# A change to a kernel

A Trainium2 kernel in Tile. Each change is traced through the code before it is run; then its result is given, and at the end why.

## The inputs

From the reference program:

~~~python
D_MODEL = 2048
BATCH = 1
SEQ = 256
DEPTH = 2
GRID_W = 64
CTX_LEN = 256
N_MIXERS = 2
N_RET_LAYERS = (DEPTH + 1) // 2
N_ATTN_LAYERS = DEPTH // 2
RET_HEADS = 8
RET_DK = D_MODEL // RET_HEADS
RET_DV = 2 * RET_DK
RET_CHUNK = 128
RET_QK_W = RET_HEADS * RET_DK
RET_V_W = RET_HEADS * RET_DV
RET_IN = 2 * RET_QK_W + 2 * RET_V_W
ATTN_HEADS = 16
ATTN_KV_HEADS = 4
ATTN_HEAD_DIM = D_MODEL // ATTN_HEADS
ATTN_GROUP = ATTN_HEADS // ATTN_KV_HEADS
WINDOW = 128
ATTN_BLOCK = 128
ATTN_Q_W = ATTN_HEADS * ATTN_HEAD_DIM
ATTN_KV_W = ATTN_KV_HEADS * ATTN_HEAD_DIM
ATTN_IN = 2 * ATTN_Q_W + 2 * ATTN_KV_W
ROPE_BASE = 10000.0
EPS = 1e-6
NEG_INF = -1e30
kernel_name = 'hybrid_retention_swa_prefix_dit'
_drawn_inputs = setup_inputs
def setup_inputs(seed: int = 0) -> dict:
    key = jax.random.key(seed)
    ks = jax.random.split(key, 20)
    f32 = jnp.float32
    def nrm(k, shape, s):
        return jax.random.normal(k, shape, f32) * s
    e = 5.0 + jnp.arange(RET_HEADS, dtype=f32)
    gamma_logit = jnp.log1p(-jnp.exp2(-e)) + e * math.log(2.0)
    return {
        'x': nrm(ks[0], (BATCH, SEQ, D_MODEL), 1.0),
        'c': nrm(ks[1], (BATCH, D_MODEL), 1.0),
        'ctx': nrm(ks[2], (BATCH, CTX_LEN, D_MODEL), 1.0),
        'c_ctx': nrm(ks[3], (D_MODEL,), 1.0),
        'norm_gain': 1.0 + nrm(ks[4], (DEPTH, D_MODEL), 0.1),
        'ada_w': nrm(ks[5], (DEPTH, D_MODEL, 3 * D_MODEL), 0.5 * D_MODEL ** -0.5),
        'ada_b': nrm(ks[6], (DEPTH, 3 * D_MODEL), 0.01),
        'ret_w_in': nrm(ks[7], (N_RET_LAYERS, D_MODEL, RET_IN), D_MODEL ** -0.5),
        'ret_decay_logit_fwd': gamma_logit[None] + nrm(ks[8], (N_RET_LAYERS, RET_HEADS), 0.1),
        'ret_decay_logit_bwd': gamma_logit[None] + nrm(ks[9], (N_RET_LAYERS, RET_HEADS), 0.1),
        'ret_norm_gain': 1.0 + nrm(ks[10], (N_RET_LAYERS, RET_V_W), 0.1),
        'ret_w_out': nrm(ks[11], (N_RET_LAYERS, RET_V_W, D_MODEL), RET_V_W ** -0.5),
        'attn_w_in': nrm(ks[12], (N_ATTN_LAYERS, D_MODEL, ATTN_IN), D_MODEL ** -0.5),
        'attn_q_gain': 1.0 + nrm(ks[13], (N_ATTN_LAYERS, ATTN_HEAD_DIM), 0.1),
        'attn_k_gain': 1.0 + nrm(ks[14], (N_ATTN_LAYERS, ATTN_HEAD_DIM), 0.1),
        'attn_sink': nrm(ks[15], (N_ATTN_LAYERS, ATTN_HEADS), 0.5),
        'attn_w_out': nrm(ks[16], (N_ATTN_LAYERS, ATTN_Q_W, D_MODEL), ATTN_Q_W ** -0.5),
    }
def setup_inputs(seed=0):
    import zlib
    import numpy as np
    out = dict(_drawn_inputs(seed))
    spreads = {}
    factors = {'ada_b': 5.403,
     'ret_norm_gain': 2.837,
     'attn_q_gain': 8.0,
     'attn_k_gain': 8.0,
     'attn_sink': 8.0}
    for name, (base, spread) in spreads.items():
        noise = np.random.default_rng([zlib.crc32(name.encode()), seed]).standard_normal(out[name].shape)
        drawn = base * np.exp(spread * noise) if base else spread * noise
        out[name] = __import__('jax').numpy.asarray(drawn.astype(out[name].dtype))
    for name, factor in factors.items():
        out[name] = (out[name] * factor).astype(out[name].dtype)
    return out
~~~

## The kernel

This version passes the check below. Parts that the changes do not touch are left out, as marked.

~~~python
import math
from contextlib import ExitStack
import numpy as np
import concourse.bass as bass
import concourse.tile as tile
from concourse import mybir
from concourse.masks import make_identity
from concourse._compat import with_exitstack
F32 = mybir.dt.float32
F32R = mybir.dt.float32r
BF16 = mybir.dt.bfloat16
AF = mybir.ActivationFunctionType
# ... lines 13 to 16 left out
D = 2048
KB = 16
T = 512
L = 256
H = 8
EPS = 1e-6
LOG2E = 1.4426950408889634
# ... lines 24 to 29 stand in the diff
C_MASK = C_EXPN + 64
C_END = C_MASK + 256
V_C = 0
V_NG = V_C + 32
V_AB = V_NG + 32
# ... lines 35 to 42 left out
def backbone(ctx: ExitStack, tc, xT_d, w0_d, wo0_d, w1_d, wo1_d, adaS_d, adaB_d,
             vec_d, cst_d, ropeR_d, ropeA_d, out_d, dbg=None):
    nc = tc.nc
    P = 128
    const = ctx.enter_context(tc.tile_pool(name="const", bufs=1))
    strm = ctx.enter_context(tc.tile_pool(name="strm", bufs=1))
    r1 = ctx.enter_context(tc.tile_pool(name="r1", bufs=1))
    ps_acc = ctx.enter_context(tc.tile_pool(name="ps_acc", bufs=5, space=PSUM))
    ps_m = ctx.enter_context(tc.tile_pool(name="ps_m", bufs=3, space=PSUM))
    dram = ctx.enter_context(tc.tile_pool(name="dram", bufs=1, space=DRAM))
    def acc_tile():
        return ps_acc.tile([P, 512], F32, name="acc", tag="acc")
# ... lines 55 to 70 left out
    sh0 = const.tile([P, KB, 2], F32, name="sh0")
    gs0 = const.tile([P, KB, 2], F32, name="gs0")
    gt0 = const.tile([P, KB, 2], F32, name="gt0")
    sh1 = const.tile([P, KB, 2], F32, name="sh1")
    gs1 = const.tile([P, KB, 2], F32, name="gs1")
    gt1 = const.tile([P, KB, 2], F32, name="gt1")
# ... lines 77 to 91 left out
    def comb(out, a, b, op):
        return nc.vector.tensor_tensor(out=out, in0=a, in1=b, op=op)
    def split(hi, lo, src):
        nc.scalar.copy(hi, src)
        return sub(lo, src, hi)
    last_lo, last_hi, last_wl, last_pe = [None], [None], [None], [None]
    def load_raw(src):
        t = strm.tile([P, 2, 512], F32, name="wraw", tag="wraw", bufs=3)
        nc.sync.dma_start(out=t, in_=src)
        return t
    def load_w(src):
        return split_w(load_raw(src))
    def split_w(raw):
        wh = strm.tile([P, 2, 512], F32R, name="wh", tag="wh", bufs=3)
        wl = strm.tile([P, 2, 512], F32R, name="wl", tag="wl", bufs=3)
        last_hi[0] = nc.scalar.copy(wh, raw).ins
        last_lo[0] = sub(wl, raw, wh).ins
        last_wl[0] = wl
        return wh, wl
    def mm3(ps, a, b, start, stop, skip=False):
        (ah, al), (bh, bl) = a, b
        nc.tensor.matmul(ps, lhsT=ah, rhs=bh, start=start, stop=False, skip_group_check=skip)
        nc.tensor.matmul(ps, lhsT=ah, rhs=bl, start=False, stop=False, skip_group_check=skip)
        return nc.tensor.matmul(ps, lhsT=al, rhs=bh, start=False, stop=stop, skip_group_check=skip).ins
    def gemm_ws(w_d, chunk, nkp, moving, n, hook=None, pre=None, tail=1):
        accs = [acc_tile()[:, :n] for _ in range(4)]
        w = {}
        for kp in range(nkp):
# ... lines 120 to 137 left out
    def gemm_ws2(w_d, chunk, nkp, s, hook=None, pre=None, tail=1):
        accs = [acc_tile() for _ in range(4)]
        w = {}
        for kp in range(nkp):
            if pre is not None:
                pre(kp)
            w[kp] = load_w(w_d[chunk, kp])
            if nkp - tail <= kp < nkp - 1:
                continue
            kps = [kp] if kp < nkp - 1 else list(range(nkp - tail, nkp))
            def passes(js_, lo):
                for j in js_:
                    js = slice(j * P, (j + 1) * P)
                    for kb in [2 * k + k2 for k in kps for k2 in range(2)]:
                        wk = w[kb // 2][lo][:, kb % 2, js]
                        if lo:
                            nc.tensor.matmul(accs[j][:, 0:L], lhsT=wk, rhs=h1(kb, s)[:, 0],
                                             start=False, stop=(kb == 2 * nkp - 1))
                        else:
                            nc.tensor.matmul(accs[j], lhsT=wk, rhs=h1(kb, s).rearrange("p a t -> p (a t)"),
                                             start=(kb == 0), stop=False)
            for js_ in ([range(4)] if kp < nkp - 1 else [[j] for j in range(4)]):
                for lo in range(2):
                    passes(js_, lo)
            if hook is not None:
                hook()
        return accs
    def gemm_ts(w_d, chunk, nkp, stat, ntok, hook=None, pre=None):
        accs = [acc_tile() for _ in range(ntok)]
        for kp in range(nkp):
            if pre is not None:
                pre(kp)
            wh, wl = load_w(w_d[chunk, kp])
            for t in range(ntok):
                for k2 in range(2):
                    kb = 2 * kp + k2
                    mm3(accs[t], stat(kb, t), (wh[:, k2, :], wl[:, k2, :]),
                        start=(kb == 0), stop=(kb == 2 * nkp - 1))
            if hook is not None:
                hook()
        return accs
# ... lines 179 to 183 left out
    def h1_stat(kb, t):
# ... lines 185 to 199 left out
    def rstd_columns(pool, parts, b0, b1, inv_n):
        n = b1 - b0
        sp = m_tile()
# ... lines 203 to 211 left out
    def token_rstd(pool, parts, blocks=(0, 4), between=None):
# ... lines 213 to 219 left out
    def modulate(t, kb, sh, dst, kinds=(0, 1)):
# ... lines 221 to 227 left out
    def scaled(t, src, kb, gs, rB, kinds=(0, 1)):
# ... lines 229 to 232 left out
    def ada_mod(kind, layer, k0, nk, src, sh, gs, gt, ntk=2):
        b = ab[:, layer, kind, k0:k0 + nk].unsqueeze(2).to_broadcast([P, nk, ntk])
        dst = {0: sh, 1: gs, 2: gt}[kind][:, k0:k0 + nk, 0:ntk]
        nc.vector.tensor_tensor(out=dst, in0=src, in1=b, op=ALU.add)
        if kind == 1:
            g = ng[:, layer, k0:k0 + nk].unsqueeze(2).to_broadcast([P, nk, ntk])
            nc.vector.scalar_tensor_tensor(out=dst, in0=dst, scalar=1.0, in1=g,
                                           op0=ALU.add, op1=ALU.mult)
    tasks, missing = [], set()
    def pump(n=1):
        for _ in range(n):
            if tasks and getattr(tasks[0], "need", None) not in missing:
                tasks.pop(0)()
# ... lines 246 to 248 left out
    def sum_jobs():
        todo = [(i, r, q, slice(64 * x, 64 * x + 64)) for i in (2, 3, 0, 1) for r in range(4) for q in range(4)
                for x in range(2)]
        for n in range(len(todo) + 3):
            if n < len(todo):
                i, r, q, x = todo[n]
                with tc.issue_after(last_hi[0]):
                    nc.scalar.dma_start(out=wS_d[i, r, q, x], in_=wo0_d[(*SUMS[i][0], r, q, x)])
            if n >= 3:
                i, r, q, x = todo[n - 3]
                pin = nc.gpsimd.tensor_copy(pin_t, last_wl[0][:, 0, 0:1].bitcast(F32)).ins
                with tc.issue_after(pin):
                    nc.gpsimd.dma_start(out=wS_d[i, r, q, x], in_=wo0_d[(*SUMS[i][1], r, q, x)], accum_op=ALU.add,
                                        max_dma_last_dim=4096)
            yield
    x1_d = dram.tile([KB, P, L], F32, name="x1_d")
    sS_d = dram.tile([4, 4, P, 2, 2, L], F32, name="sS_d")
    v_d = dram.tile([P, 4, 512], F32, name="v_d")
    gamT_d = dram.tile([2, 4, H, P], F32, name="gamT_d")
    crow_d = dram.tile([2, D], F32, name="crow_d")
    pb_cm = tc.tile_pool(name="pb", bufs=1, side="right")
    pb = pb_cm.__enter__()
    def wide(tag, name, bufs=1):
        return pb.tile([P, 512], F32, name=name, tag=tag, bufs=bufs)
    xl = vec[:, V_LGT:V_LGT + 16]
    def sm(nm):
        return pb.tile([P, 16], F32, name=nm, tag=nm)
# ... lines 276 to 282 left out
    def decay_logs(e):
        t, t2, acc = sm("t"), sm("t2"), sm("lacc")
# ... lines 285 to 288 left out
        nc.vector.tensor_scalar(out=acc, in0=t2, scalar1=2.0 / 19, scalar2=None, op0=ALU.mult)
        for k in range(8, -1, -1):
            nc.vector.scalar_tensor_tensor(out=acc, in0=acc, scalar=2.0 / (2 * k + 1), in1=t2 if k else t,
                                           op0=ALU.add, op1=ALU.mult)
        nc.vector.scalar_tensor_tensor(out=acc, in0=xl, scalar=0.0, in1=acc, op0=ALU.min, op1=ALU.subtract)
        nc.vector.tensor_scalar(out=lg2, in0=acc, scalar1=LOG2E, scalar2=None, op0=ALU.mult)
    def decay_tables():
        expn = cst[:, C_EXPN:C_EXPN + 64].rearrange("p (a b) -> p a b", a=8)
        for dr in range(2):
            nc.vector.tensor_tensor(
                out=gam16[:, 4 * dr:4 * dr + 4, :], in0=expn[:, 4 * dr:4 * dr + 4, :],
                in1=lg2[:, 8 * dr:8 * dr + 8].unsqueeze(1).to_broadcast([P, 4, 8]), op=ALU.mult)
        nc.gpsimd.tensor_tensor(out=gam.rearrange("p a b -> p (a b)"), in0=two.to_broadcast([P, 64]),
                                in1=gam16.rearrange("p a b -> p (a b)"), op=ALU.pow)
        nc.gpsimd.tensor_tensor(out=gam16.rearrange("p a b -> p (a b)"), in0=gam.rearrange("p a b -> p (a b)"),
                                in1=sixt.to_broadcast([P, 64]), op=ALU.mult)
    with tc.tile_pool(name="pa", bufs=1) as pa:
        x01 = pa.tile([P, 2, T], F32, name="x01")
        xp = [x01] + [r1.tile([P, 2, T], F32, name="xp", tag=f"hl{k}") for k in range(1, 8)]
# ... lines 308 to 314 stand in the diff
        ab1 = const.tile([P, KB], F32, name="ab1")
        nc.vector.tensor_scalar(out=ab1, in0=ab[:, 0, 1, :], scalar1=1.0, scalar2=None, op0=ALU.add)
        e = decay_exp()
        pe = [None]
        def after():
            return tc.issue_after(pe[0]) if pe[0] is not None else ExitStack()
        warm = m_tile()
        def keep_warm(src, n=512):
            with after():
                pe[0] = nc.tensor.matmul(warm[:, :n], lhsT=ident, rhs=src[:, :n], start=True, stop=True).ins
        for i in range(9):
            k0, nk = (2 * i, 2) if i < 7 else (i + 7, 1)
            src = xp[k0 // 2][:, k0 % 2:k0 % 2 + nk, :]
            nc.sync.dma_start(out=src, in_=xT_d[:, k0:k0 + nk, :])
            sq = sqb[:, i % 2, :nk, :]
            keep_warm(src[:, 0, :])
            if i == 0:
                nc.scalar.activation(ssq2, src, AF.Square)
                continue
            nc.scalar.activation(sq, src, AF.Square)
# ... lines 335 to 342 left out
        strips, raws = {}, {}
        def strip_load(u, gs_=range(4)):
            kbs = units[u]
            n = 256 * len(kbs)
            for g in gs_:
                t = pa.tile([P, 4, 512], F32, name="araw", tag="araw", bufs=7).rearrange("p j c -> p (j c)")[:, :4 * n]
                src = adaS_d[kbs[0] // 2, g] if n == 512 else adaS0[kbs[0], g]
                nc.sync.dma_start(out=t, in_=src.rearrange("p j c -> p (j c)"))
                raws[u, g] = t.rearrange("p (j c) -> p j c", j=4)
        def strip(u, gs_=range(4)):
            n = 256 * len(units[u])
            for g in gs_:
                if g == 0:
                    strips[u] = m_tile()
                raw = raws.pop((u, g))
# ... lines 358 to 370 left out
        def modulation(u, rB):
# ... lines 372 to 374 left out
            with after():
                for b in range(2 * nb):
                    bs = slice(b * P, (b + 1) * P)
# ... lines 378 to 407 left out
        def part0(kb, passes=range(3)):
# ... lines 409 to 417 left out
        def part1(kbs, js_=range(4)):
            wh, wl = w[1]
            for j in js_:
# ... lines 421 to 427 left out
                if kbs[0] == 0:
                    nc.scalar.copy(g0[:, j, :], ps)
                else:
                    last_lo[0] = nc.vector.tensor_tensor(out=g0[:, j, :], in0=ps, in1=g0[:, j, :],
                                                         op=ALU.add).ins
        strip_load(0)
        raw0 = load_raw(w0_d[0, 0])
# ... lines 435 to 440 left out
        with after():
            bp = token_rstd(pb, [ssq], between=first)
        w[0] = [strm.tile([P, 2, 512], F32R, name=nm, tag=nm, bufs=3) for nm in ("wh", "wl")]
        nc.scalar.copy(w[0][0], raw0)
        strip_copy(0)
# ... lines 446 to 452 stand in the diff
        strip_load(1, [2, 3])
        part0(0)
        strip(1)
        w[1] = split_w(raw1)
        strip_load(2, [0, 1, 2])
        strip_copy(1)
        with tc.issue_after(last_lo[0]):
            decay_logs(e)
        part1([0], [0])
        strip_turn(1, rB)
# ... lines 463 to 465 left out
        raw0 = load_raw(w0_d[0, 1])
        strip(2)
        strip_load(3)
        raw1 = load_raw(w0_d[2, 1])
        w2 = split_w(raw0)
        raw0 = load_raw(w0_d[0, 2])
# ... lines 472 to 519 left out
    top = {}
    def open_top(name):
        top["cm"] = tc.tile_pool(name=name, bufs=1)
# ... lines 523 to 525 left out
    def open_slots(name):
        open_top(name)
        top["h"] = top["pool"].tile([P, 5, T], F32R, name=name + "_h")
        top["l"] = top["pool"].tile([P, 5, T], F32R, name=name + "_l")
    def slot_h(s):
        return r2_h[:, s, :] if s < 11 else top["h"][:, s - 11, :]
    def slot_l(s):
        return r2_l[:, s, :] if s < 11 else top["l"][:, s - 11, :]
# ... lines 534 to 539 left out
    def unit(m, u):
        if (m, u) not in units:
# ... lines 542 to 544 left out
            elif n == "h":
                t = hT_h[:, 2 * i:2 * i + 2, :]
            else:
                t = (r1 if n == "H" else top["pool"]).tile([P, 2, T], F32R, name="bop",
# ... lines 549 to 552 left out
    def raw_tile():
        i = ring[ring_n[0] % len(ring)]
        ring_n[0] += 1
        if i is None:
            return strm.tile([P, 2, 512], F32, name="wraw", tag="wraw", bufs=3)
        n, i = i
        return (r1 if n == "H" else top["pool"]).tile([P, 2, 512], F32, name="wraw",
                                                      tag=f"hl{i}" if n == "H" else f"t{i}")
    def prep(m, us):
        raw = raw_tile().rearrange("p h (f t) -> p h f t", f=2)
        nc.sync.dma_start(out=raw[:, :len(us)], in_=uB_d[m, us[0]:us[-1] + 1].rearrange("h p f t -> p h f t"))
# ... lines 564 to 569 stand in the diff
        def rope(blk, s):
            if blk == 0:
                return ropeR[:, s, 0:4].unsqueeze(2).to_broadcast([P, 4, 64])
            return ropeR[:, s, 4:68].unsqueeze(1).to_broadcast([P, 4, 64])
# ... lines 574 to 604 stand in the diff
            def t2(i):
                return top["pool"].tile([P, 2, 2, L], F32, name="vt", tag=f"T{i}")
            for kp in range(4):
                ra, rb = t2(0), t2(1)
                r = [ra[:, 0], ra[:, 1], rb[:, 0], rb[:, 1]]
                for j, x in enumerate(r):
                    k, c = 2 * kp + 8 * (j % 2), half(j // 2)
                    nc.gpsimd.tensor_tensor(out=x, in0=hT_h[:, k:k + 2, c].bitcast(F32),
                                            in1=hl[k // 2][:, :, c].bitcast(F32), op=ALU.add)
                yield
                a11, a12, a21, a22 = r
                for out, x, y, op in ((a22, a21, a22, ALU.add), (a21, a11, a21, ALU.subtract),
                                      (a11, a22, a11, ALU.subtract), (a12, a12, a11, ALU.subtract)):
                    nc.gpsimd.tensor_tensor(out=out, in0=x, in1=y, op=op)
                yield
                for i, x in enumerate((a22, a11, a21, a12)):
                    t = stat_tile()
                    split(t[:, 0], t[:, 1], x)
                    nc.scalar.dma_start(out=sS_d[i, kp], in_=t.bitcast(F32))
                    if i % 2:
                        yield
        def stat_tile():
            return top["pool"].tile([P, 2, 2, L], F32R, name="vS", tag="S", bufs=3)
        def stat_load(i, kp):
            t = stat_tile()
            nc.sync.dma_start(out=t.bitcast(F32), in_=sS_d[i, kp])
            return lambda k2, c: (t[:, 0, k2, c], t[:, 1, k2, c])
        def plain(i, k, kp):
# ... lines 633 to 711 stand in the diff
            split(slot_h(sl)[:, cx], slot_l(sl)[:, cx], ps[:, cx])
            sw = pb.tile([P, L], F32, name="sw", tag="sw", bufs=2)
            nc.scalar.copy(sw[0:64], ps[64:128, 0:L])
            nc.scalar.copy(sw[64:128], ps[0:64, 0:L])
            t1 = pb.tile([P, L], F32, name="t1", tag="t1", bufs=2)
# ... lines 717 to 719 left out
            split(slot_h(sl)[:, 0:L], slot_l(sl)[:, 0:L], t1)
        def v_evac(accs):
            for t in range(4):
                split(slot_h(4 + t)[:, :], slot_l(4 + t)[:, :], accs[t])
        def g_evac(accs):
            sg = pb.tile([P, 4, 512], F32, name="sg", tag="sg")
# ... lines 726 to 730 left out
        def decays(h):
            rows = pb.tile([P, 512], F32, name="rows", tag="rows")
            for dr in range(2):
                src = gamT_d[dr, 0:2, h, :].unsqueeze(0).to_broadcast([P, 2, P])
                nc.scalar.dma_start(out=rows[:, 256 * dr:256 * dr + 256].rearrange("p (k t) -> p k t", k=2), in_=src)
            dd = pb.tile([P, P], F32, name="dd", tag="dd")
# ... lines 737 to 742 left out
        def scores(h, base, kb, rows, dd):
            if True:
                nq = T if kb >= 2 else L
                ko = (L if kb >= 2 else 0) + (kb % 2) * P
                sp = m_tile()
# ... lines 748 to 751 left out
                pt = pb.tile([P, T], F32, name="pt", tag="pt", bufs=2)
# ... lines 753 to 774 left out
        def output(h, f, sg, ssq, gated):
# ... lines 776 to 786 left out
            else:
                nc.scalar.copy(sg[:, f, :], op)
# ... lines 789 to 794 left out
        def parts(h, u, to=None):
            a, b, c, d = (u[:, 2 * k:2 * k + 2, L * t:L * t + L] for k in range(2) for t in range(2))
            for m, x, y, op in ((M4, a, c, ALU.subtract), (M1, a, d, ALU.add), (M6, a, b, ALU.add),
                                (M7, c, d, ALU.add), (M3, b, d, ALU.subtract)):
                ue = pb.tile([P, 2, L], F32, name="ue", tag="ue", bufs=2)
                now = to is not None and m in (M1, M4)
                (nc.vector if now else nc.gpsimd).tensor_tensor(out=ue, in0=x, in1=y, op=op)
                if now:
                    split(to[m][:, :, 0:L], to[m][:, :, L:T], ue)
                else:
                    (nc.gpsimd if h == H - 2 else nc.scalar).dma_start(out=uB_d[m, h], in_=ue)
            for m, x in ((M2, a), (M5, d)):
# ... lines 807 to 813 stand in the diff
            nc.tensor.transpose(cp[0:32, 0:P], crT, ident)
            nc.scalar.copy(cT[0:32, 0:P], cp[0:32, 0:P])
            nc.scalar.dma_start(out=crow_d.rearrange("t (k p) -> (t k) p", p=P), in_=cT[0:32, 0:P])
        def decay_task(h):
            tasks.append(lambda: rd.update({h: decays(h)}))
        def score_tasks(h, base):
            for kb in (2, 3, 0, 1):
                tasks.append(lambda kb=kb: scores(h, base, kb, *rd[h]))
        def output_tasks(h, sg, gated=True):
            st = {}
            def first(f):
                if f == 0:
                    st["ssq"] = pb.tile([P, T], F32, name="ossq", tag="ossq")
                output(h, f, sg, st["ssq"], gated)
            def norm():
                st["rs"] = rstd_columns(pb, [st["ssq"]], 0, 4, 1.0 / 512)
            def last(f):
                if f == 0:
                    st["bp"] = rstd_rows(st["rs"], m_tile(), 0, 4)
                for i in range(2):
                    spill(h, f + i, sg, st["bp"])
                if f and gated:
                    parts(h, sg)
            for f in (0, 2):
                tasks.append(lambda f=f: (first(f), first(f + 1)))
            tasks.append(norm)
            for f in (0, 2):
                tasks.append(lambda f=f: last(f))
        decay_task(0)
        for i in range(4):
            qk_evac(qk0[i], i, 0)
        sg = g0
        for j in range(4):
# ... lines 847 to 855 stand in the diff
            accs = gemm_ws(w0_d, 3 * h, 8, h_mov, T, hook=hook)
            while tasks:
                pump()
            for i in range(4):
                qk_evac(accs[i], i, 0)
            if h % 2 == 0:
                for i in range(2):
                    tasks.append(lambda i=i: v_load(i))
            score_tasks(h, 0)
            if h == H - 1:
                v_evac(gemm_ts(w0_d, 3 * h + 1, 8, h_stat, 4, hook=hook))
            else:
                sg = g_evac(gemm_ws(w0_d, 3 * h + 2, 8, h_mov, T, hook=hook))
            while tasks:
# ... lines 870 to 876 stand in the diff
        open_top("wx")
        sg = pb.tile([P, 4, 512], F32, name="sg", tag="sg")
        output_tasks(H - 1, sg, gated=False)
        for i, u in zip((1, 2, 4, 5, 6), range(2, 7)):
            tasks.insert(i, lambda u=u: prep(M1, [u]))
        tasks.insert(7, lambda: prep(M4, [0]))
        for u in range(7):
            if u:
                tasks.append(lambda u=u: prep(M4, [u]))
            if u < 2:
                tasks.append(lambda u=u: prep(M1, [u]))
        accs = gemm_ws(w0_d, 3 * H - 1, 8, h_mov, T, hook=lambda: pump(3), tail=2)
        for f in range(4):
            z = pb.tile([P, T], F32, name="z", tag="pt", bufs=2)
            nc.scalar.activation(z, accs[f], AF.Silu)
            nc.vector.tensor_tensor(out=sg[:, f, :], in0=sg[:, f, :], in1=z, op=ALU.mult)
        while tasks:
            pump()
        parts(H - 1, sg, {m: unit(m, H - 1) for m in (M1, M4)})
# ... lines 896 to 900 left out
    with tc.tile_pool(name="pc", bufs=1, side="right") as pc:
        x1 = pc.tile([P, KB, T], F32, name="x1")
        ssq = pc.tile([P, T], F32, name="ssq1")
        rB = pc.tile([P, T], F32, name="rB1")
# ... lines 905 to 925 left out
        def merged(out, acc, neg=False):
# ... lines 927 to 942 left out
        def residual(kbs, s):
# ... lines 944 to 946 left out
            for i, kb in enumerate(kbs):
                g = ngt[:, kb:kb + 1] if kb < 8 and s == 0 else gt0[:, kb, s:s + 1]
# ... lines 949 to 954 left out
        def stage(ms, weights, done, hook):
            for r in range(4):
                accs = {m: [(m_tile if m == M1 else acc_tile)() for _ in range(2)] for m in ms}
                n1, n2 = slice(2 * r, 2 * r + 2), slice(8 + 2 * r, 10 + 2 * r)
                for kq in range(4):
                    for m, w in zip(ms, weights(r, kq)):
                        piece(accs[m], w, m, kq)
# ... lines 962 to 967 stand in the diff
            stage((m,), weights, lambda r, m, *a: done(r, *a), hook)
        def two(r):
            return [2 * r, 2 * r + 1]
        def weights1(r, kq):
            b, a = quarter(wo0_d[1, 1], r, kq), quarter(wo0_d[0, 0], r, kq)
            yield split_w(b)
            comb(a, a, b, ALU.subtract)
            yield split_w(a)
        def done1(r, m, accs, n1, n2):
            for j in range(2):
                merged(x1[:, 8 + 2 * r + j, lat if m == M4 else cx], accs[j], neg=True)
            if m == M1:
                comb(x1[:, n1, lat], x1[:, n2, cx], x1[:, n2, lat], ALU.add)
        def hook1(r, kq):
            if kq == 1:
                prep(M5, two(r))
        def done_m5(r, accs, n1, n2):
            for j in range(2):
                merged(x1[:, 2 * r + j, cx], accs[j])
            comb(x1[:, n1, lat], x1[:, n1, lat], x1[:, n1, cx], ALU.add)
# ... lines 988 to 1066 left out
        k_acc = [acc_tile() for _ in range(4)]
        w = {}
        def k_part(kp, ts_):
            for t in ts_:
                for k2 in range(2):
                    kb = 2 * kp + k2
                    mm3(k_acc[t], h1_stat(kb, t), (w[kp][0][:, k2, :], w[kp][1][:, k2, :]),
                        start=(kb == 0), stop=(kb == KB - 1))
        for kp in range(3):
            w[kp] = load_w(w1_d[0, kp])
            k_part(kp, (0, 1))
        for kp in range(8):
            if kp >= 3:
                w[kp] = load_w(w1_d[0, kp])
            for kb in (2 * kp, 2 * kp + 1):
                mod1(kb, bp if kb < 2 else rB)
            if kp == 0:
                nc.scalar.copy(rB[:, cx], bp[:, cx])
            k_part(kp, (2, 3) if kp < 3 else range(4))
        if dbg:
# ... lines 1087 to 1092 stand in the diff
        sgT = pe.tile([P, KB, L], F32, name="sgT")
        nsink = pe.tile([P, 16], F32, name="nsink")
        nc.vector.tensor_scalar(out=nsink, in0=vec[:, V_SINK:V_SINK + 16], scalar1=-1.0, scalar2=None,
                                op0=ALU.mult)
        gains = [vec[:, V_QG:V_QG + P], vec[:, V_KG:V_KG + P]]
        gtab = [ropeA, pe.tile([P, 2, 2, P], F32, name="ktab")]
        for i in (1, 0):
            tb, gv = gtab[i], gains[i]
            gsw = pe.tile([P, P], F32, name="gsw", tag="nsw", bufs=2)
# ... lines 1102 to 1108 left out
        def head_norm(ps, gain, tab, dst_h, dst_l):
# ... lines 1110 to 1119 left out
            else:
                sw = pe.tile([P, 4, P], F32, name="nsw", tag="nsw", bufs=2)
                src = ps.rearrange("p (a s f) -> p a s f", s=2, f=32)
                dsw = sw.rearrange("p h (a s f) -> p (h a) s f", s=2, f=32)
                for s in range(2):
                    nc.scalar.copy(dsw[:, :, s, :], src[:, :, 1 - s, :])
                nc.vector.tensor_tensor(out=t1, in0=v4, in1=tab[:, 0, :].unsqueeze(1).to_broadcast([P, 4, P]),
                                        op=ALU.mult)
                nc.vector.tensor_tensor(out=sw, in0=sw, in1=tab[:, 1, :].unsqueeze(1).to_broadcast([P, 4, P]),
                                        op=ALU.mult)
                nc.vector.tensor_tensor(out=t1, in0=t1, in1=sw, op=ALU.add)
            nc.vector.tensor_tensor(out=t1, in0=t1, in1=rs.unsqueeze(2).to_broadcast([P, 4, P]), op=ALU.mult)
# ... lines 1132 to 1134 left out
            split(dst_h, dst_l, tp.rearrange("p (h t) -> p h t", h=4))
        for t in range(4):
            ts_ = slice(t * P, (t + 1) * P)
            head_norm(k_acc[t], gains[1], gtab[1][:, t] if t < 2 else None,
                      r2_h[:, 0:4, ts_], r2_l[:, 0:4, ts_])
        accs = gemm_ts(w1_d, 1, 8, h1_stat, 4)
# ... lines 1141 to 1154 stand in the diff
                          slot_h(s)[:, :].rearrange("p (h t) -> p h t", h=4),
                          slot_l(s)[:, :].rearrange("p (h t) -> p h t", h=4))
        def attend(c, t):
            s = 8 + 2 * (c % 2) + t
            st = {}
            def score(j):
                if j == 0:
                    st["prob"] = pe.tile([P, 4, 512], F32, name="prob", tag="prob")
                    for nm_ in ("nm", "sm", "es"):
                        st[nm_] = pe.tile([P, 4], F32, name=nm_, tag=nm_, bufs=2)
                nm = st["nm"]
                qs = slice(j * P, (j + 1) * P)
                sp = m_tile()
                mm3(sp, (slot_h(s)[:, qs], slot_l(s)[:, qs]), (slot_h(c)[:, :], slot_l(c)[:, :]), True, True)
                ms = slice((1 - t) * P, (2 - t) * P)
                mk = cst[:, C_MASK + t * P:C_MASK + (t + 1) * P]
                nc.vector.tensor_tensor(out=sp[:, ms], in0=sp[:, ms], in1=mk, op=ALU.add)
                mx = pe.tile([P, 1], F32, name="mx", tag="mx", bufs=3)
                nc.vector.reduce_max(mx, sp, axis=AX.X)
# ... lines 1174 to 1176 left out
                nc.scalar.activation(st["prob"][:, j, :], sp, AF.Exp, scale=ASCALE, bias=nm[:, j:j + 1],
                                     accum_out=st["sm"][:, j:j + 1])
# ... lines 1179 to 1196 left out
            def output():
# ... lines 1198 to 1207 left out
                split(u4[:, :, 0, ts_], u4[:, :, 1, ts_], ut)
            for j in range(4):
                tasks.append(lambda j=j: score(j))
            tasks.append(normalise)
            tasks.extend([lambda: None] * GAP1)
            for kb in range(4):
                tasks.append(lambda kb=kb: turn(kb))
            tasks.extend([lambda: None] * GAP2)
            output.need = c
            tasks.append(output)
        missing.update(range(4))
        for ch in ORDER:
            c = int(ch[1])
            if ch[0] == "g":
                gate(c)
                missing.discard(c)
            else:
# ... lines 1225 to 1230 stand in the diff
            for j in range(4):
                kb = 4 * g + j
                if j == 0:
                    if g == 0:
                        xo = pe.tile([P, 4, 512], F32, name="xo", tag="prob").rearrange("p (s j) t -> p s (j t)", s=2)
# ... lines 1236 to 1238 left out
                if g == 3:
                    for c in (slice(L, T), slice(0, L)):
                        nc.vector.scalar_tensor_tensor(out=xb, in0=accs[j][:, c], scalar=gt1[:, kb, 0:1],
                                                       in1=xb, op0=ALU.mult, op1=ALU.add)
                    nc.scalar.dma_start(out=out_d[kb], in_=xb)
                    continue
                half = pe.tile([P, 4, P], F32, name="half", tag=("nsw", "nt1")[j % 2], bufs=2).rearrange("p h f -> p (h f)")[:, :L]
                nc.scalar.activation(half, accs[j][:, L:T], AF.Copy, scale=gt1[:, kb, 0:1])
                nc.vector.scalar_tensor_tensor(out=xb, in0=accs[j][:, 0:L], scalar=gt1[:, kb, 0:1],
# ... lines 1248 to 1253 stand in the diff
    rows = np.repeat(np.arange(4, dtype=np.float32), 64)
    cols = np.tile(np.arange(64, dtype=np.float32), 4)
    out = []
    for pos in (rows, cols):
        ang = (pos[:, None] * inv[None, :]).astype(np.float32)
        c, s = np.cos(ang).astype(np.float32), np.sin(ang).astype(np.float32)
        out.append((np.concatenate([c, c], 1), np.concatenate([-s, s], 1)))
    return out
def _constants():
# ... lines 1263 to 1275 left out
    ca = np.concatenate([ra[0][0], ra[1][0]], 1).reshape(2, 128, 128)
# ... lines 1277 to 1279 left out
def _pieces(w, k2=2):
# ... lines 1281 to 1319 left out
_ORDER = ["xT", "w0", "wo0", "w1", "wo1", "adaS", "adaB", "vec", "cst", "ropeR", "ropeA"]
def kernel(**inputs):
# ... lines 1322 to 1326 left out
    args = [nc.dram_tensor(f"in_{k}", arrays[f"in_{k}"].shape, mybir.dt.from_np(arrays[f"in_{k}"].dtype),
                           kind="ExternalInput").ap() for k in _ORDER]
    args.append(nc.dram_tensor("out_T", (16, 128, 256), F32, kind="ExternalOutput").ap())
# ... lines 1330 to 1334 left out
~~~

## The check

Each version is built for the chip and then run in the instruction-level simulator with its race detector on. The run must end, and the outputs must be finite and agree with the reference within bounds. A version can fail by a data race, a semaphore race, a deadlock, NaN or inf, wrong values, a read of memory that it has not written, or a refusal by the build. The simulator fills memory that was never written with NaN and refuses most reads of bytes that still belong to an earlier tile. Tile gives a tile its slot at its first write; tiles of one tag take their slots in the order in which the code first writes them, while other ready work may be reordered; a deadlock over slots is found when the kernel is built.

## Change 1, to the kernel above

~~~diff
--- before.py
+++ after.py
@@ -24,6 +24,7 @@
 GAP1, GAP2 = 5, 2
 ORDER = "q0 g0 q1 g1 q2 g2 q3 g3".split()
 PUMP = 2
+VORDER = ("X0 Z0 X1 Z1 X2 Z2 X3 Z3", "Y0 Z0 Y1 Z1 Y2 Z2 Z3 Y3", "X0 Y0 X1 Y1 Y2 Y3 X2 X3", "Y0 Y1 Y2 Y3")
 ASCALE = 128.0 ** -0.5
 C_T1, C_T2 = 0, 128
 C_EXPN = 256
@@ -308,7 +309,7 @@
         ssq2 = strm.tile([P, 2, 512], F32, name="ssq2", tag="wl", bufs=3)
         sqb = pb.tile([P, 2, 2, 512], F32, name="sqb", tag="sg")
         ssq = wide("rows", "ssq")
-        cpad = wide("aacc1", "cpad").rearrange("p (k t) -> p k t", t=32)
+        cpad = pb.tile([P, 1024], F32, name="cpad", tag="aacc1")[:, :512].rearrange("p (k t) -> p k t", t=32)
         nc.gpsimd.memset(cpad, 0.0)
         nc.scalar.activation(cact.rearrange("p k t -> p (k t)"), vec[:, V_C:V_C + 32], AF.Silu)
         nc.vector.tensor_copy(cpad[:, :, 0:2], cact)
@@ -446,7 +447,7 @@
         last = modulation(0, bp)
         with tc.issue_after(last):
             last_lo[0] = sub(w[0][1], raw0, w[0][0]).ins
-        rB = wide("aacc0", "rB")
+        rB = pb.tile([P, 1024], F32, name="rB", tag="aacc0")[:, :512]
         nc.scalar.copy(rB, bp)
         strip_load(1, [0, 1])
         raw1 = load_raw(w0_d[2, 0])
@@ -564,6 +565,34 @@
         for i, u in enumerate(us):
             b = unit(m, u)
             split(b[:, :, 0:L], b[:, :, L:T], raw[:, i])
+    def ada_parts(cpool, rpool, parts, ntk):
+        n = 0
+        for layer, kind in parts:
+            part = 3 * layer + kind - 2
+            asum = rpool.tile([P, 4, KB, ntk], F32, name="asum", tag=f"asum{ntk}")
+            for q in range(4):
+                crow = cpool.tile([P, ntk, 512], F32, name="crow", tag="crow")
+                nc.sync.dma_start(out=crow, in_=crow_d[:ntk, q * 512:(q + 1) * 512].unsqueeze(0)
+                                  .to_broadcast([P, ntk, 512]))
+                yield
+                for kb in range(0, KB, 2):
+                    raw = rpool.tile([P, 2, 512], F32, name="abraw", tag=f"aacc{n % 2}")
+                    n += 1
+                    nc.sync.dma_start(out=raw, in_=adaB_d[16 * part + kb:16 * part + kb + 2, q].rearrange("k p c -> p k c"))
+                    for k in range(2):
+                        for t in range(ntk):
+                            junk = rpool.tile([P, 512], BF16, name="ajunk", tag="ajunk")
+                            nc.vector.scalar_tensor_tensor(
+                                out=junk, in0=raw[:, k], scalar=1.0, in1=crow[:, t, :],
+                                op0=ALU.mult, op1=ALU.mult, accum_out=asum[:, q, kb + k, t:t + 1])
+                    if (kb, q) != (KB - 2, 3):
+                        yield
+            sh, gs, gt = (sh0, gs0, gt0) if layer == 0 else (sh1, gs1, gt1)
+            nc.vector.tensor_tensor(out=asum[:, 0:2], in0=asum[:, 0:2], in1=asum[:, 2:4], op=ALU.add)
+            nc.vector.tensor_tensor(out=asum[:, 0], in0=asum[:, 0], in1=asum[:, 1], op=ALU.add)
+            ada_mod(kind, layer, 0, KB, asum[:, 0], sh, gs, gt, ntk)
+            yield
+    sums = sum_jobs()
     if True:
         ropeR = pb.tile([P, 2, 68], F32, name="ropeR")
         nc.sync.dma_start(out=ropeR, in_=ropeR_d)
@@ -574,31 +603,7 @@
         def grid(x):
             return x.rearrange("p (r c) -> p r c", r=4)
         def ada_jobs():
-            n = 0
-            for part, (layer, kind) in enumerate([(0, 2), (1, 0), (1, 1), (1, 2)]):
-                ntk = 1 if part == 3 else 2
-                asum = pb.tile([P, 4, KB, ntk], F32, name="asum", tag=f"asum{ntk}")
-                for q in range(4):
-                    crow = top["pool"].tile([P, 2, 512], F32, name="crow", tag="crow")
-                    nc.sync.dma_start(out=crow[:, :ntk],
-                                      in_=crow_d[:ntk, q * 512:(q + 1) * 512].unsqueeze(0).to_broadcast([P, ntk, 512]))
-                    yield
-                    for kb in range(KB):
-                        raw = wide(f"aacc{n % 4}", "abraw")
-                        n += 1
-                        nc.sync.dma_start(out=raw, in_=adaB_d[16 * part + kb, q])
-                        for t in range(ntk):
-                            junk = pb.tile([P, 512], BF16, name="ajunk", tag="ajunk")
-                            nc.vector.scalar_tensor_tensor(
-                                out=junk, in0=raw, scalar=1.0, in1=crow[:, t, :],
-                                op0=ALU.mult, op1=ALU.mult, accum_out=asum[:, q, kb, t:t + 1])
-                        if (kb, q) != (KB - 1, 3):
-                            yield
-                sh, gs, gt = (sh0, gs0, gt0) if layer == 0 else (sh1, gs1, gt1)
-                nc.vector.tensor_tensor(out=asum[:, 0:2], in0=asum[:, 0:2], in1=asum[:, 2:4], op=ALU.add)
-                nc.vector.tensor_tensor(out=asum[:, 0], in0=asum[:, 0], in1=asum[:, 1], op=ALU.add)
-                ada_mod(kind, layer, 0, KB, asum[:, 0], sh, gs, gt, ntk)
-                yield
+            yield from ada_parts(top["pool"], pb, ((0, 2), (1, 0), (1, 1)), 2)
         def half(j):
             return (slice(0, L), slice(L, T))[j]
         def stat_jobs():
@@ -633,79 +638,104 @@
             return lambda k2, c: h_stat_at(8 * k + 2 * kp + k2, slice(i * L + c.start, i * L + c.stop))
         def h_stat_at(kb, c):
             return hT_h[:, kb, c], h_l(kb)[:, c]
+        vring = [None, 0, None, 1, None, 2]
+        def vraw(src):
+            n = vring[0 if not state["r"] else state["r"] % len(vring)]
+            state["r"] += 1
+            t = strm.tile([P, 2, 512], F32, name="wraw", tag="wraw", bufs=3) if n is None else \
+                (pb if n < 2 else top["pool"]).tile([P, 2, 512], F32, name="vraw", tag=("aacc0", "aacc1", "crow")[n])
+            nc.sync.dma_start(out=t, in_=src)
+            return t
         def vpair(h):
             ca, cb = 3 * h + 1, 3 * h + 4
-            vt = [None] * 4
-            def prod(accs, stat, w, kp, start=True, stop=True):
+            q1, e, f = ([wide(g, n, b) for g, b in gs] for n, gs in
+                        (("vq", [("pt", 2)] * 2), ("ve", [("ue", 2)] * 2), ("vf", [("rows", 1), ("ossq", 1)])))
+            acc, vt, raws, sp, st, formed = {}, [None] * 4, {}, {}, {}, set()
+            def load(g, m, kp):
+                def need(*bs):
+                    for b in bs:
+                        if (g, b, kp) not in raws:
+                            raws[g, b, kp] = vraw(w0_d[ca if b % 10 == 1 else cb, kp + 4 * (b // 20)])
+                need(*{"X0": (11,), "Z0": (11, 12), "Y1": (22,), "Z1": (22,), "X2": (21,), "Y2": (11,),
+                       "Y3": ()}[f"{m}{g}"])
+                i = {"Z0": 0, "Y1": 1, "Z1": 3, "Y2": 2}.get(f"{m}{g}")
+                if i is not None:
+                    st[g, m, kp] = stat_load(i, kp)
+                else:
+                    st[g, m, kp] = plain(*{"X0": (0, 0), "X2": (0, 1), "Y3": (1, 1)}[f"{m}{g}"], kp)
+            def form(g, m, kp):
+                pool = nc.gpsimd.tensor_tensor
+                if (g, m) == (0, "Z"):
+                    vt[kp] = top["pool"].tile([P, 2, 512], F32, name="vt", tag=f"T{kp}")
+                    pool(out=vt[kp], in0=raws[0, 12, kp], in1=raws[0, 11, kp], op=ALU.subtract)
+                elif (g, m) == (1, "Y"):
+                    pool(out=vt[kp], in0=raws[1, 22, kp], in1=vt[kp], op=ALU.subtract)
+                elif (g, m) == (2, "Y"):
+                    formed.add((2, kp))
+                    comb(raws[2, 11, kp], vt[kp], raws[2, 11, kp], ALU.subtract)
+                if g == 2 and (2, 21, kp) in raws and ((2, kp) in formed or m == "Y"):
+                    pool(out=vt[kp], in0=raws[2, 21, kp], in1=vt[kp], op=ALU.subtract)
+            def parted(g, m, kp):
+                src = {"X0": 11, "Z1": 22, "X2": 21, "Y2": 11}.get(f"{m}{g}")
+                sp[g, m, kp] = split_w(raws[g, src, kp] if src else vt[kp])
+            def mm(g, m, kp):
+                if (g, m) in ((0, "X"), (0, "Z"), (1, "Y"), (2, "X")) and kp == 0:
+                    acc[m] = [acc_tile() for _ in range(2)]
+                new = (g, m) in ((0, "X"), (0, "Z"), (1, "Y"), (2, "X"))
+                w = sp[g, m, kp]
                 for t in range(2):
                     for k2 in range(2):
-                        mm3(accs[t], stat(k2, slice(t * P, t * P + P)), (w[0][:, k2, :], w[1][:, k2, :]),
-                            start=start and (kp, k2) == (0, 0), stop=stop and (kp, k2) == (3, 1), skip=not start)
+                        mm3(acc[m][t], st[g, m, kp](k2, slice(t * P, t * P + P)), (w[0][:, k2, :], w[1][:, k2, :]),
+                            start=new and (kp, k2) == (0, 0), stop=(kp, k2) == (3, 1), skip=not new)
                 vhook()
-            q1, e, f = ([wide(g, n, b) for g, b in gs] for n, gs in
-                        (("vq", [("pt", 2)] * 2), ("ve", [("ue", 2)] * 2), ("vf", [("rows", 1), ("ossq", 1)])))
-            X, Z = ([acc_tile() for _ in range(2)] for _ in range(2))
-            for kp in range(4):
-                b11, b12 = load_raw(w0_d[ca, kp]), load_raw(w0_d[cb, kp])
-                vt[kp] = top["pool"].tile([P, 2, 512], F32, name="vt", tag=f"T{kp}")
-                nc.gpsimd.tensor_tensor(out=vt[kp], in0=b12, in1=b11, op=ALU.subtract)
-                prod(X, plain(0, 0, kp), split_w(b11), kp)
-                prod(Z, stat_load(0, kp), split_w(vt[kp]), kp)
-            for t in range(2):
-                nc.scalar.copy(q1[t], X[t])
-                comb(e[t], Z[t], q1[t], ALU.add)
-            Y = [acc_tile() for _ in range(2)]
-            for kp in range(4):
-                b22 = load_raw(w0_d[cb, kp + 4])
-                nc.gpsimd.tensor_tensor(out=vt[kp], in0=b22, in1=vt[kp], op=ALU.subtract)
-                prod(Y, stat_load(1, kp), split_w(vt[kp]), kp)
-                prod(Z, stat_load(3, kp), split_w(b22), kp, start=False)
-            for t in range(2):
-                comb(f[t], Z[t], q1[t], ALU.add)
-                comb(f[t], Y[t], f[t], ALU.add)
-                nc.scalar.dma_start(out=v_d[:, t], in_=f[t])
-            X = [acc_tile() for _ in range(2)]
-            for kp in range(4):
-                b21, b11 = load_raw(w0_d[ca, kp + 4]), load_raw(w0_d[ca, kp])
-                comb(b11, vt[kp], b11, ALU.subtract)
-                nc.gpsimd.tensor_tensor(out=vt[kp], in0=b21, in1=vt[kp], op=ALU.subtract)
-                prod(X, plain(0, 1, kp), split_w(b21), kp)
-                prod(Y, stat_load(2, kp), split_w(b11), kp, start=False)
-            for t in range(2):
-                comb(X[t], X[t], q1[t], ALU.add)
-                comb(e[t], Y[t], e[t], ALU.add)
-                nc.scalar.dma_start(out=v_d[:, 2 + t], in_=e[t])
-            for kp in range(4):
-                prod(Y, plain(1, 1, kp), split_w(vt[kp]), kp, start=False)
-            for t in range(2):
-                split(slot_h(4 + t)[:, :], slot_l(4 + t)[:, :], X[t])
-                comb(Y[t], Y[t], q1[t], ALU.add)
-                split(slot_h(6 + t)[:, :], slot_l(6 + t)[:, :], Y[t])
+                if (g, m, kp) == (0, "X", 3):
+                    for t in range(2):
+                        nc.scalar.copy(q1[t], acc["X"][t])
+                if (g, m, kp) == (0, "Z", 3):
+                    for t in range(2):
+                        comb(e[t], acc["Z"][t], q1[t], ALU.add)
+                if (g, m, kp) == (1, "Z", 3):
+                    for t in range(2):
+                        comb(f[t], acc["Z"][t], q1[t], ALU.add)
+                if (g, m, kp) == (1, "Y", 3):
+                    for t in range(2):
+                        comb(f[t], acc["Y"][t], f[t], ALU.add)
+                        nc.scalar.dma_start(out=v_d[:, t], in_=f[t])
+                if (g, m, kp) == (2, "Y", 3):
+                    for t in range(2):
+                        comb(e[t], acc["Y"][t], e[t], ALU.add)
+                        nc.scalar.dma_start(out=v_d[:, 2 + t], in_=e[t])
+                for i, done in ((4, (2, "X", 3)), (6, (3, "Y", 3))):
+                    if (g, m, kp) == done:
+                        for t in range(2):
+                            comb(acc[m][t], acc[m][t], q1[t], ALU.add)
+                            split(slot_h(i + t)[:, :], slot_l(i + t)[:, :], acc[m][t])
+            steps = [(g, x[0], int(x[1])) for g, xs in enumerate(VORDER) for x in xs.split()]
+            n = len(steps)
+            for i in range(n + 3):
+                for stage, back in ((load, 0), (form, 1), (parted, 2), (mm, 3)):
+                    if 0 <= i - back < n:
+                        stage(*steps[i - back])
         def v_load(i):
             raw = load_raw(v_d[:, 2 * i:2 * i + 2])
             for t in range(2):
                 split(slot_h(4 + 2 * i + t)[:, :], slot_l(4 + 2 * i + t)[:, :], raw[:, t])
-        jobs, sums, stats = ada_jobs(), sum_jobs(), stat_jobs()
-        state = {"n": 0, "v": 0}
-        def ada(n):
-            with tc.issue_after(last_lo[0]):
-                for _ in range(n):
-                    next(jobs, None)
+        jobs, stats = ada_jobs(), stat_jobs()
+        state = {"n": 0, "v": 0, "r": 0}
         def hook():
             state["n"] += 1
             n = state["n"]
-            if n > 2:
+            if n > 2 and n % 3:
                 next(sums, None)
             next(stats, None)
-            if n > 10:
-                ada(2)
+            if n > 8:
+                with tc.issue_after(last_lo[0]):
+                    next(jobs, None)
             pump()
         def vhook():
             state["v"] += 1
-            if state["v"] % 2:
+            if state["v"] % 4 == 0:
                 next(sums, None)
-            else:
-                ada(1)
         def qk_evac(ps, i, base):
             blk, sl = i % 2, base + i
             cx = slice(L, T)
@@ -807,7 +837,7 @@
                 nc.scalar.dma_start(out=uB_d[m, h], in_=x)
         rd = {}
         def crow_rows():
-            cT = wide("aacc1", "cT")
+            cT = pb.tile([P, 1024], F32, name="cT", tag="aacc1")
             crT = cT[:, P:P + 32]
             nc.gpsimd.tensor_copy(crT.rearrange("p (t k) -> p t k", t=2), cact.rearrange("p k t -> p t k"))
             cp = m_tile()
@@ -847,9 +877,9 @@
             nc.scalar.activation(sg[:, j, :], sg[:, j, :], AF.Silu)
         score_tasks(0, 0)
         v_evac(gemm_ts(w0_d, 1, 8, h_stat, 4, hook=hook))
+        crow_rows()
         while tasks:
             pump()
-        tasks.append(crow_rows)
         for h in range(1, H):
             output_tasks(h - 1, sg)
             decay_task(h)
@@ -870,7 +900,7 @@
                 pump()
             if h % 2 and h < H - 1:
                 vpair(h)
-        for g_ in (jobs, sums, stats):
+        for g_ in (jobs, stats):
             for _ in g_:
                 pass
         close_top()
@@ -962,6 +992,7 @@
                         if kq == 3:
                             done(r, m, accs[m], n1, n2)
                     hook(r, kq)
+                    next(sums, None)
         def single(m, src, done, hook):
             def weights(r, kq):
                 yield split_w(quarter(src, r, kq))
@@ -1087,6 +1118,15 @@
             dbg("x1", x1)
     close_top()
     open_slots("r2z")
+    ada1_cm = tc.tile_pool(name="ada1", bufs=1)
+    ada1_pool = ada1_cm.__enter__()
+    ada1 = ada_parts(ada1_pool, ada1_pool, ((1, 2),), 1)
+    def ada1_hook():
+        with tc.issue_after(last_lo[0]):
+            next(ada1, None)
+    def hook1():
+        pump(PUMP)
+        ada1_hook()
     with tc.tile_pool(name="pe", bufs=1, side="right") as pe:
         ropeA = pe.tile([P, 2, 2, P], F32, name="ropeA")
         nc.sync.dma_start(out=ropeA, in_=ropeA_d)
@@ -1141,14 +1181,14 @@
         for t in range(4):
             split(slot_h(4 + t)[:, :], slot_l(4 + t)[:, :], accs[t])
         def gate(c):
-            accs = gemm_ws2(w1_d, 2 + c, 8, 0, hook=lambda: pump(PUMP))
+            accs = gemm_ws2(w1_d, 2 + c, 8, 0, hook=hook1)
             for j in range(4):
                 z = sgT[:, 4 * c + j, :]
                 nc.scalar.copy(z, accs[j][:, L:T])
                 nc.vector.tensor_tensor(out=z, in0=accs[j][:, 0:L], in1=z, op=ALU.add)
                 nc.scalar.activation(z, z, AF.Silu)
         def queries(c):
-            accs = gemm_ts(w1_d, 6 + c, 8, h1_stat, 2, hook=lambda: pump(PUMP))
+            accs = gemm_ts(w1_d, 6 + c, 8, h1_stat, 2, hook=hook1)
             for t in range(2):
                 s = 8 + 2 * (c % 2) + t
                 head_norm(accs[t], gains[0], gtab[0][:, t],
@@ -1225,6 +1265,8 @@
                 queries(c)
                 for t in range(2):
                     attend(c, t)
+        for _ in ada1:
+            pass
         for g in range(4):
             accs = gemm_ws2(wo1_d, g, 8, 1, pre=(lambda kp: pump(5 if kp < 6 else 100)) if g == 0 else None,
                             tail=1 if g < 3 else 2)
@@ -1248,6 +1290,7 @@
                                                in1=xb, op0=ALU.mult, op1=ALU.add)
                 nc.gpsimd.tensor_tensor(out=xb, in0=xb, in1=half, op=ALU.add)
                 nc.scalar.dma_start(out=out_d[kb], in_=xb)
+    ada1_cm.__exit__(None, None, None)
     close_top()
 def _rope_tables(n2):
     inv = (np.float32(10000.0) ** (-np.arange(n2, dtype=np.float32) / np.float32(n2))).astype(np.float32)
~~~

### Trace

**Step 1. The hunks.**
- `VORDER` is added: four phases of step names.
- `cpad`, `rB` and `cT` become 1024 wide on tags `aacc1`/`aacc0`.
- `ada_parts(cpool, rpool, parts, ntk)` replaces the body of `ada_jobs`: `crow` on tag `crow`, `abraw` now [P,2,512] on `aacc{n % 2}`, two `kb` per trip. `sums` is created earlier.
- `vraw` is new: a ring over `wraw` (strm), `aacc0`, `aacc1` (pb) and `crow` (top pool).
- `vpair` becomes a four-stage pipeline: load, form, parted, mm.
- `hook` calls `next(jobs)` once, for n > 8. `vhook` no longer advances ada.
- `crow_rows` is called directly. `sums` is no longer drained here; `stage` advances it.
- Part (1,2) moves to a pool `ada1`, advanced by a new `hook1` and drained before the output projection.

**Step 2. Widened `aacc` tags.** Previously four `aacc` tags of 2 KiB existed; now two of 4 KiB. The sum is equal. `cpad[:, :512]` and `rB[:, :512]` are the former shapes. `cT` is indexed as `cT[:, P:P + 32]` and `cT[0:32, 0:P]`, inside 1024. Nothing breaks here.

**Step 3. Indices of `ada_parts`.** `part = 3 * layer + kind - 2` gives 0, 1, 2, 3 for (0,2), (1,0), (1,1), (1,2), as the old enumeration did. For kb = 0 rows 16·part+0 and +1 are loaded, at kb = 14 rows +14 and +15. `raw[:, k]` pairs with `asum[:, q, kb + k, ...]`. All 16 columns of every q are written before the adds.

**Step 4. Where `crow_d` is written.** `crow_rows()` runs after h = 0's `gemm_ts`, whose 8 hooks leave n = 8. The first `next(jobs)` is at n = 9, so the DRAM write precedes the first `crow` load in the code. This order holds.

**Step 5. The life of one `crow` tile.** Each q does one `next` for the load:
`nc.sync.dma_start(out=crow, ...)` then `yield`,
then eight `next` calls for kb = 0, 2, ..., 14, each reading `crow[:, t, :]`. A q therefore takes 9 calls. For q = 3 the last kb skips its yield and runs on to the final one, so it is 9 again: 36 per part, 108 for three. The tile is dead only after a multiple of 9 calls.

**Step 6. How many calls precede each `vpair`.** h = 0 gives 8 hooks (`gemm_ts(w0_d, 1, 8, ...)`). For h = 1 to 7 there are two 8-trip gemms, 16 hooks; `gemm_ws` has its hook line left out, but its loop is `for kp in range(nkp)` with nkp = 8 and tail = 1. The total is 8 + 112 = 120 hooks, hence 112 calls against 108 needed, which fits the count as designed.
- Before `vpair(1)`: n = 24, calls = 16 = 9 + 7. q = 1's `crow` is loaded and kb 0 to 10 are done; kb 12 and 14 still have to read it.
- Before `vpair(3)`: 48 = 36 + 9 + 3, live.
- Before `vpair(5)`: 80 = 72 + 8, live.

**Step 7. Does `vpair` take that slot?** `vring = [None, 0, None, 1, None, 2]`, and index 2 selects `top["pool"].tile(..., tag="crow")`. `ada_jobs` passes `top["pool"]` as `cpool`, so it is the same pool and tag. The tile names no `bufs`, and `open_top` sets `bufs=1`. In phase 0 the loads are X0:11 (r = 0, wraw), Z0:12 (r = 1, aacc0), X1 (r = 2, wraw), Z1 (r = 3, aacc1), X2 (r = 4, wraw), Z2 (r = 5, crow). So r = 5 in the first `vpair` writes a new `crow` tile while the old one has two kb pairs of readers to come.

**Step 8. Can those readers run first?** `vhook` only advances `sums`, so no `next(jobs)` occurs inside `vpair`. The outstanding reads are traced at h = 2's hooks. The slot is freed only when every accessor of the old tile is done. The question is whether reordering may pull those reads ahead.

The next read uses `abraw` with n = 8 + 6 = 14, tag `aacc0`. Its first write must follow all `vraw` tiles of `aacc0` that the code writes earlier: r = 1, 7, 13, 19. The full count of loads is 8 (phase 0) + 4 (`22`, phase 1) + 8 (phase 2) = 20, so r = 19 is X3's `21`, kp = 3.
- r = 19 is released only after `parted`, i.e. `split_w`, which writes `wh`/`wl`.
- `wh`/`wl` have 3 buffers and are first written in code order, so that split comes after the split of (0, Z, 2).
- (0, Z, 2) splits `vt[2]`, formed by `pool(out=vt[kp], in0=raws[0, 12, kp], ...)` from r = 5.
- r = 5 waits for the old `crow`, which waits for the readers of `abraw` n = 14.

The ring is closed. A second edge says the same: the reads are inside `tc.issue_after(last_lo[0])`, and by then `last_lo` is a sub from a split later than all of `vpair`'s.

**Step 9. Is the ring schedule dependent?** No edge depends on timing: slots, tag order and data dependencies only. An unseen hook count in `gemm_ws` would have to give x with 2x and 6x both multiples of 9, which an 8-trip loop calling the hook once a trip does not.

**Step 10. The `aacc` sharing alone.** An `abraw` tile is loaded and fully read within one `next`, so none is live across `vpair`. That sharing is sound; of the tags that `vraw` borrows, only `crow` spans yields.

**Step 11. The pipeline's accumulators.** X and Z take four of five `acc` slots. Y's pair is first written in phase 1, after X's copies to `q1` at (0, X, 3). Phase 2's X follows Z's release at (1, Z, 3): Z3 precedes Y3 in `VORDER[1]`. `q1`, `e` and `f` are written before they are read. `formed` orders the two uses of `vt` in phase 2: Y0 forms `11` before `vt` becomes `21 - vt`, and X's own split takes raw `21`. No fault appears.

**Step 12. `sums`.** It needs 131 calls. Hooks give 78 (n from 3 to 120 not divisible by 3), three `vpair`s of 28 steps give 21, total 99, so items 0 to 95 have both DMAs: sums 2, 3 and 0. Sum 1 is finished in `stage`. The lines where its consumer and `pin_t` stand are left out, so nothing is concluded there.

**Step 13. `ada1`.** Gates and queries give 64 hooks against 36 needed, and the rest is drained before `gt1` is used. `crow` has its own pool there, so Step 7 does not recur.

**Step 14. Weighing.** The one fault found is certain on every schedule: `vraw`'s `crow` tile in `vpair(1)` and the suspended ada generator's unread `crow`. No value is ever produced, so wrong data cannot come earlier. The forecast is a slot deadlock, reported while the kernel is being built.

Verdict before the run: it deadlocks (chance of passing: 6 in 100).

### Result

The version deadlocked.

~~~text
DeadlockException: Deadlock detected!
Tile wraw_10128 (needed by I-10129, InstDMACopy from kernel.py::940) is waiting for a slot of tag 'hl0' of pool 'r1' (bufs=1); all of that tag's slots are held by hl_234.
Tile wraw_10176 (needed by I-10177, InstDMACopy from kernel.py::940) is waiting for a slot of tag 'hl1' of pool 'r1' (bufs=1); all of that tag's slots are held by hl_416.
Tile wraw_10228 (needed by I-10229, InstDMACopy from kernel.py::940) is waiting for a slot of tag 'hl2' of pool 'r1' (bufs=1); all of that tag's slots are held by hl_513.
Tile wraw_10230 (needed by I-10231, InstDMACopy from kernel.py::940) is waiting for a slot of tag 'hl3' of pool 'r1' (bufs=1); all of that tag's slots are held by hl_633.
Tile vraw_2652 (needed by I-2653, InstDMACopy from kernel.py::647) is waiting for a slot of tag 'crow' of pool 'vs' (bufs=1); all of that tag's slots are held by crow_2289.
Tile dd_4437 (needed by I-4438, InstTensorScalarPtr from kernel.py::767) is waiting for a slot of tag 'dd' (without tag= or offset=, a tile's tag is its name) of pool 'pb' (bufs=1); all of that tag's slots are held by dd_3542.
Tile vraw_2952 (needed by I-2953, InstDMACopy from kernel.py::647) is waiting for a slot of tag 'aacc1' of pool 'pb' (bufs=1); all of that tag's slots are held by vraw_2758.
Tile vraw_3039 (needed by I-3040, InstDMACopy from kernel.py::647) is waiting for a slot of tag 'aacc0' of pool 'pb' (bufs=1); all of that tag's slots are held by vraw_2903.
Tile wraw_2804 (needed by I-2805, InstDMACopy from kernel.py::647) is waiting for a slot of tag 'wraw' (without tag= or offset=, a tile's tag is its name) of pool 'strm' (bufs=3); all of that tag's slots are held by wraw_2630, wraw_2672, wraw_2715.
Tile vS_2737 (needed by I-2738, InstDMACopy from kernel.py::635) is waiting for a slot of tag 'S' of pool 'vs' (bufs=3); all of that tag's slots are held by vS_2654, vS_2697, vS_2717.
[cut]
~~~

## Trying a fix

Steps 7 and 8 found this fault: `vraw_2652` at line 647 waits for tag `crow` of pool `vs`, held by `crow_2289`, whose remaining reads come after `vpair(1)`. The repair drops entry 2 from `vring`, so the slot belongs to `ada_parts` alone and needs no extra space.

~~~diff
--- before.py
+++ after.py
@@ -639,5 +639,5 @@
         def h_stat_at(kb, c):
             return hT_h[:, kb, c], h_l(kb)[:, c]
-        vring = [None, 0, None, 1, None, 2]
+        vring = [None, 0, None, 1]
         def vraw(src):
             n = vring[0 if not state["r"] else state["r"] % len(vring)]
~~~

No `vraw` tile waits for `crow` any more. With 20 loads per pair the ring restarts at `wraw`. On `aacc0` and `aacc1` every tile's last reader now precedes the next load in the code, for example r = 9 ends at trip 13 and r = 13 loads at trip 17. Three `wraw` slots suffice. The risks left open are the space of `ada1` and the left-out consumer of sum 1. Chance of passing: 82 in 100.

The patched version passed the check.

The run confirms that taking `crow` out of `vring` ends the deadlock; the version was not run on a chip. The risks that the forecast left open, the space of `ada1` and the consumer of sum 1, did not fail the check. This cures the fault and gives up one borrowed load slot in `vpair`; the `"crow"` choice in `vraw` is now dead. `ada1` needed no mending, since its `crow` has its own pool.

## Why change 1 failed

The rule comes from the message and the stated Tile behaviour: a tag's tiles are first written in code order, and a slot stays held until its readers are done. A read that stands later in the code may still be moved ahead when it is ready; here it could not be, because by Step 8 the remaining `crow` reads need an `abraw` on `aacc0` that must follow `vpair`'s last `vraw` there. Before the change `vpair` loaded its weights only through `load_raw`, on `wraw`, and left `crow` to the ada generator. The `aacc` tags can be shared, because an `abraw` is loaded and read within one `next`.

On a chip. The build stops while the instructions are being ordered, so no program exists and nothing reaches a chip.

The trace in hindsight. The forecast was right, and by the right cause. Steps 5 to 8 decided it: they hold on the call count, on the load that takes `crow`, and on the ring through `aacc0`. Step 7's pool question is settled by the message. Step 6 rested on the left-out hook line of `gemm_ws` and said so; the result fits 8 a gemm. Step 12 left `pin_t` and sum 1's consumer open; the patched version keeps both, which settles them for the check. No second fault was named, and none showed once the first was gone.

To carry over. When a new load ring borrows a bufs=1 tag that a generator also uses, count the generator's calls up to that point. If the generator still holds a tile across a yield there, its remaining reads must not wait, through a slot, a tag's order, data or an added edge, for anything that needs the borrower's tile. Having the last read stand in the code before the borrower's first write is the simple way to be sure, but a later read that is free to run first does no harm.
